# A change to a kernel

A Trainium2 kernel in raw Bass. Each change is traced through the code before it is run; then its result is given, and at the end why.

## The inputs

From the reference program:

~~~python
D_MODEL = 1024
BATCH = 1
SEQ = 512
DEPTH = 2
DEC_BATCH = 1
DEC_SEQ = 256
PAST_LEN = 128
HEAD_DIM = 64
N_ATT_HEADS = 8
N_KV_HEADS = 2
ATT_WIDTH = N_ATT_HEADS * HEAD_DIM
KV_WIDTH = N_KV_HEADS * HEAD_DIM
WINDOW = 128
BLOCK = 128
ROT_DIM = HEAD_DIM // 4
ROPE_THETA = 500000.0
MLSTM_WIDTH = D_MODEL - ATT_WIDTH
N_MLSTM_HEADS = 4
MLSTM_HEAD_DIM = MLSTM_WIDTH // N_MLSTM_HEADS
CHUNK = 128
CONV_WIDTH = 3
MIX_WIDTH = ATT_WIDTH + MLSTM_WIDTH
OFF_AQ = 0
OFF_AK = OFF_AQ + ATT_WIDTH
OFF_AV = OFF_AK + KV_WIDTH
OFF_MQ = OFF_AV + KV_WIDTH
OFF_MK = OFF_MQ + MLSTM_WIDTH
OFF_MV = OFF_MK + MLSTM_WIDTH
OFF_MO = OFF_MV + MLSTM_WIDTH
OFF_G = OFF_MO + MLSTM_WIDTH
N_GATE_COLS = 4 * N_MLSTM_HEADS
IN_WIDTH = OFF_G + N_GATE_COLS
N_MEM = 256
N_X_HEADS = 4
X_HEAD_DIM = D_MODEL // N_X_HEADS
N_EXPERTS = 16
N_GROUPS = 4
EXPERTS_PER_GROUP = N_EXPERTS // N_GROUPS
TOP_K = 2
D_FF_EXPERT = 512
MOE_BLOCK = 128
ALPHA = (2.0 * DEPTH) ** 0.25
BETA = (8.0 * DEPTH) ** -0.25
~~~

The reference program's inputs, by name, type and shape:

~~~text
x_prompt: float32 [1, 512, 1024]
x_sample: float32 [1, 256, 1024]
mem_prompt: float32 [1, 256, 1024]
mem_sample: float32 [1, 256, 1024]
w_in: float32 [2, 1024, 2832]
gate_bias: float32 [2, 16]
conv_w: float32 [2, 3, 1024]
conv_b: float32 [2, 1024]
attn_sink: float32 [2, 8]
attn_norm_g: float32 [2, 512]
mlstm_norm_g: float32 [2, 512]
w_out: float32 [2, 1024, 1024]
ln1_g: float32 [2, 1024]
ln1_b: float32 [2, 1024]
wq_mem: float32 [2, 1024, 1024]
wkv_mem: float32 [2, 1024, 2048]
wo_mem: float32 [2, 1024, 1024]
ln2_g: float32 [2, 1024]
ln2_b: float32 [2, 1024]
router_w: float32 [1024, 16]
router_bias: float32 [16]
w_gate: float32 [2, 16, 1024, 512]
w_up: float32 [2, 16, 1024, 512]
w_down: float32 [2, 16, 512, 1024]
ln3_g: float32 [2, 1024]
ln3_b: float32 [2, 1024]
~~~

## The kernel

This version passes the check below. Parts that the changes do not touch are left out, as marked.

~~~python
from contextlib import ExitStack
import numpy as np
import concourse.bass as bass
from concourse import mybir
F32 = mybir.dt.float32
I32 = mybir.dt.int32
U32 = mybir.dt.uint32
ALU = mybir.AluOpType
ACT = mybir.ActivationFunctionType
AX = mybir.AxisListType
P = 128
DEPTH = 2
D = 1024
KD = D // P
SEQS = (512, 256)
T = sum(SEQS)
NC = T // P
CHUNKS = tuple(n // P for n in SEQS)
BASE = (0, CHUNKS[0])
SEQ_OF = tuple(s for s in range(2) for _ in range(CHUNKS[s]))
HD = 64
NH = 8
NKV = 2
GRP = NH // NKV
ATT = NH * HD
# ... lines 26 to 31 left out
OFF_K, OFF_MQ, OFF_MK, OFF_MV, OFF_MO, OFF_G = 512, 768, 1280, 1792, 2304, 2816
NG = 16
NMEM = 256
# ... lines 35 to 37 left out
NE = 16
# ... lines 39 to 41 left out
BLOCKS = (2 * T - NE) // P + NE
XBLOCKS = BLOCKS + 1
ALPHA = (2.0 * DEPTH) ** 0.25
NEG = -1e30
SLOTS = 3
FAR = 1.0e6
C_ID, C_STRICT, C_ONES, C_MASK = 0, 128, 256, 384
# ... lines 49 to 56 left out
C_ALL = C_IOTA + XBLOCKS
# ... lines 58 to 90 left out
GROUP_ORDER = [(c, n) for c in range(NC) for n in range(NKV)]
STREAM = ([("cv", 4 + j, s) for j in range(4) for s in range(2)] + [("cv", j, s) for j in range(4) for s in range(2)]
# ... lines 93 to 99 left out
def keys_of(c):
    s = SEQ_OF[c]
    lo, hi = max(c - 1, BASE[s]), min(c + 1, BASE[s] + CHUNKS[s] - 1)
    return lo, hi - lo + 1, (lo - c + 1) * P
def tile_plan():
    place, used, turn = {}, [0] * 8, {}
    def add(key, banks):
        b = banks[turn.get(banks, 0) % len(banks)]
        turn[banks] = turn.get(banks, 0) + 1
        place[key] = (b, used[b])
# ... lines 110 to 118 stand in the diff
    for k in ("gi", "gf", "gs", "kt0", "kt1"):
        add((k,), every)
    for c in range(NC):
        add(("qt", c), every)
    add(("cw",), every)
    add(("zt",), every)
# ... lines 125 to 185 left out
    for c in range(NC):
        for h in range(2):
            add(("x3", c, h), (0, 1, 2, 3))
# ... lines 189 to 196 stand in the diff
    ("mem", ("mt", KD - 1)), ("wk0", ("km", 3)), ("wk1", ("km", KD - 1)), ("wv0", ("vm", 2 * MC - 1, 1)),
    ("wv1", ("vm", 2 * MC - 1, 1)), ("wq0", ("qx", 3, 1)), ("wq1", ("qx", KD - 1, 1)),
# ... lines 199 to 204 stand in the diff
                  stop_after=None):
    slots_x = nc.dram_tensor("slots_x", [XBLOCKS * P, D], F32).ap()
    slots_y = nc.dram_tensor("slots_y", [XBLOCKS * P, D], F32).ap()
    with ExitStack() as ctx:
        def sb(name, cols, dt=F32):
            return ctx.enter_context(nc.sbuf_tensor(name, [P, cols], dt))
        def sem(name):
            s = ctx.enter_context(nc.semaphore(name))
            return s
        layer_sems = []
        def lsem(name):
            s = sem(name)
            layer_sems.append(s)
            return s
        banks = [ctx.enter_context(nc.psum_tensor(f"bank{i}", [P, 512], F32)) for i in range(8)]
# ... lines 220 to 222 left out
        xT = xt_t[:, :].rearrange("p (k t) -> p k t", k=KD)
# ... lines 224 to 230 left out
        cst = sb("constants", C_ALL)
        gmix = sb("mixer_norm_gains", D)
        esc = sb("silu_exp", 512)
# ... lines 234 to 237 left out
        rbias = sb("router_bias_rows", NE)
# ... lines 239 to 242 left out
        ident = cst[:, C_ID:C_ID + P]
# ... lines 244 to 246 left out
        def unit_view(name, cols, k=KD):
            s = UNIT[name] % SLOTS
            return ring[:, s * 4096:s * 4096 + k * cols].rearrange("p (k n) -> p k n", k=k)
# ... lines 250 to 265 left out
        lng = z[:, 0:D]
        lnb = z[:, D:2 * D]
        xb = xt_t[:, 0:1024]
        xbT = xt_t[:, 1024:2048].rearrange("p (k t) -> p k t", k=KD)
        gact = xt_t[:, 2048:2560]
# ... lines 271 to 276 stand in the diff
            r_at[0] += n
            return a if dt == F32 else a.bitcast(dt)
        NS_ = NC * NE
# ... lines 280 to 283 left out
        r_cmp, r_be, r_bei = rt(XBLOCKS * NE), rt(XBLOCKS), rt(XBLOCKS, I32)
        r_nbi = rt(1, I32)
        r_slots, gw = rt(2 * NC), rt(2 * NC)
        slot_ids = rt(2 * NC, I32)
# ... lines 288 to 295 stand in the diff
        drained = [lsem(f"drained{b}") for b in range(8)]
        unit_loaded = [lsem(f"unit_loaded{s}") for s in range(SLOTS)]
        rows_loaded = lsem("layer_rows_loaded")
# ... lines 299 to 323 left out
        x_ready = lsem("x_ready")
# ... lines 325 to 329 left out
        x_loaded = lsem("block_x_loaded")
# ... lines 331 to 335 left out
        g_filled = lsem("block_gate_filled")
        g_ready = lsem("block_silu_ready")
        u_filled = lsem("block_up_filled")
# ... lines 339 to 341 left out
        y_filled = lsem("block_y_filled")
# ... lines 343 to 347 left out
        def tile_filled(eng, key):
            b, use = TILES[key]
            eng.wait_ge(filled[b], use + 1)
        def tile_drained(eng, key):
            b, use = TILES[key]
            eng.wait_ge(drained[b], use + 1)
        def bank_of(key):
            return banks[TILES[key][0]]
        def drain_sem(key):
            return drained[TILES[key][0]]
        def sw_at(g, d, n, sc, lo, hi):
            if d == 0:
                o = sum(n - q for q in range(sc)) + lo - sc
            else:
                o = sum(q + 1 for q in range(sc)) + lo
            o = (g % 2) * 2 * SW_DIR + d * SW_DIR + o * P
# ... lines 364 to 409 stand in the diff
                        src = w[l].rearrange("(k p) n -> p k n", p=P)[:, :, off:off + 512]
# ... lines 411 to 418 stand in the diff
                    sp.wait_ge(scattered, l * (16 * 2 * NC) + 16 * 2 * NC)
                    sp.dma_start(xb, slots_x[0:P, :]).then_inc(x_loaded, 16)
                    gs, us, ds = 2, 0, 1
                    with sp.Fori(0, n_blocks) as b:
                        e = sp.value_load(r_bei[0:1, bass.ds(b, 1)], min_val=0, max_val=NE - 1)
                        wv = ring[:, gs * 4096:(gs + 1) * 4096].rearrange("p (k n) -> p k n", k=KD)
                        sp.wait_ge(g_filled, b + 1)
                        sp.dma_start(wv, w_gate[l, e].rearrange("(k p) n -> p k n", p=P)).then_inc(g_loaded, 16)
                        wv = ring[:, us * 4096:(us + 1) * 4096].rearrange("p (k n) -> p k n", k=KD)
                        sp.wait_ge(u_filled, b + 1)
                        sp.dma_start(wv, w_up[l, e].rearrange("(k p) n -> p k n", p=P)).then_inc(u_loaded, 16)
                        sp.wait_ge(xT_filled, 2 * b + 2)
                        sp.dma_start(xb, slots_x.rearrange("(b p) d -> b p d", p=P)[b + 1]).then_inc(x_loaded, 16)
# ... lines 432 to 437 stand in the diff
                    m = 0
                    for g, (h, s) in enumerate(ML_GROUPS):
                        for sc in range(CHUNKS[s]):
                            for d in range(2):
                                pool.wait_ge(d_exp, m + 1)
                                diag = dec[:, d, 0:P] if d == 0 else dec[:, d, sc * P:(sc + 1) * P]
                                sign = 1 if d == 0 else -1
                                nc.gpsimd.affine_select(out=diag, in_=diag, compare_op=ALU.is_ge, fill=0.0, base=0,
                                                        pattern=[[sign, P]], channel_multiplier=-sign).then_inc(d_masked, 1)
                                m += 1
                    pool.wait_ge(ids_ready, 1)
                    pool.wait_ge(zeros_stored, 64)
                    for a in range(2):
                        for c in range(NC):
                            nc.gpsimd.indirect_dma_start(
                                slots_x[:, :], bass.IndirectOffsetOnAxis(ap=slot_ids[:, a * NC + c:a * NC + c + 1].bitcast(U32), axis=0),
                                x[:, c, :], None).then_inc(scattered, 16)
                    n_blocks = pool.value_load(r_nbi[0:1, 0:1], min_val=1, max_val=BLOCKS)
                    pool.wait_ge(y_stored, 16 * n_blocks + 16)
                    pool.sem_inc(all_stored, 1)
                    pool.wait_ge(all_stored, 1)
                    for c in range(NC):
                        for a in range(2):
                            nc.gpsimd.indirect_dma_start(
                                gath[:, a, c, :], None, slots_y[:, :],
                                bass.IndirectOffsetOnAxis(ap=slot_ids[:, a * NC + c:a * NC + c + 1].bitcast(U32), axis=0)).then_inc(gathered[c], 16)
                @block.scalar
                def _(act):
                    steps = [0]
                    def step(ins):
                        steps[0] += 1
                        ins.then_inc(act_done, 1)
                        act.wait_ge(act_done, steps[0])
# ... lines 471 to 476 left out
                        return nc.scalar.activation(out, out, ACT.Exp, scale=-0.5)
                    def drain_copy(key, out, cols, parts=P):
# ... lines 479 to 495 stand in the diff
                                             bank_of(("q", c))[:, :].rearrange("p (t j d) -> p t j d", j=GRP, t=NKV),
                                             ACT.Copy).then_inc(drain_sem(("q", c)), 1)
# ... lines 498 to 500 left out
                    tile_filled(act, ("gs",))
                    step(nc.scalar.activation(rows[:, 0, 512:T], bank_of(("gs",))[0:8, 0:256], ACT.Copy))
                    nc.scalar.activation(rows[:, 1, 512:T], bank_of(("gs",))[0:8, 256:512], ACT.Copy).then_inc(drain_sem(("gs",)), 1)
# ... lines 504 to 510 left out
                    for c in range(NC):
                        key = ("qt", c)
                        tile_filled(act, key)
                        nc.scalar.activation(qT[:, :, c * P:(c + 1) * P],
                                             bank_of(key)[:, :].rearrange("p (j t) -> p j t", j=GRP), ACT.Copy).then_inc(drain_sem(key), 1)
# ... lines 516 to 519 left out
                    def stream_tile(key):
                        if key[0] == "cv":
                            i = STREAM.index(key)
                            n = SEQS[key[2]]
                            lo = BASE[key[2]] * P
# ... lines 525 to 532 stand in the diff
                            tile_filled(act, key)
                            nc.scalar.activation(va[:, key[1], :, 0:MD], bank_of(key)[:, :].rearrange("p (h d) -> p h d", h=MH),
                                                 ACT.Copy).then_inc(drain_sem(key), 1)
# ... lines 536 to 541 stand in the diff
                        w = slot_tiles(i)
                        for half in range(2):
                            if i:
                                for j in (2 * half, 2 * half + 1):
                                    key = ("pt", i - 1, j)
                                    n = keys_of(GROUP_ORDER[i - 1][0])[1] * P
                                    tile_filled(act, key)
                                    nc.scalar.activation(ptb[:, j, 0:n], bank_of(key)[:, 0:n], ACT.Copy).then_inc(drain_sem(key), 1)
# ... lines 550 to 565 left out
                    for c in range(NC):
                        last = nc.scalar.activation(esc[:, :], y[:, c, 0:ATT], ACT.Square, accum_out=st[:, 20 + c:21 + c])
                        step(last)
                    rstd(st[:, 20:26], st[:, 20:26], 6, 1.0 / ATT, eps_rms).then_inc(att_rs, 1)
                    own(att_rs)
                    for c in range(NC):
                        key = ("yt", c, 0)
                        tile_filled(act, key)
                        nc.scalar.activation(xT[:, 0:4, c * P:(c + 1) * P],
                                             bank_of(key)[:, :].rearrange("p (k t) -> p k t", k=4), ACT.Copy).then_inc(drain_sem(key), 1)
                        tile_drained(act, key)
                    m, last_st = 0, None
                    for g in range(9):
                        if g < 8:
                            h, s = ML_GROUPS[g]
                            n = CHUNKS[s]
                            for d in range(2):
                                key = ("rb", g, d)
                                tile_filled(act, key)
                                nc.scalar.activation(rbc[:, d, 0:n * P], bank_of(key)[:, 0:n * P], ACT.Copy).then_inc(drain_sem(key), 1)
# ... lines 586 to 612 left out
                    for c in range(NC):
                        key = ("yt", c, 1)
                        tile_filled(act, key)
                        nc.scalar.activation(xT[:, 4:8, c * P:(c + 1) * P],
                                             bank_of(key)[:, :].rearrange("p (k t) -> p k t", k=4), ACT.Copy).then_inc(drain_sem(key), 1)
                        tile_drained(act, key)
                    def load_ln(i, g_, b_):
                        act.dma_start(lng, g_[l].partition_broadcast(P)).then_inc(ln_rows_loaded[i], 16)
                        act.dma_start(lnb, b_[l].partition_broadcast(P)).then_inc(ln_rows_loaded[i], 16)
                    def ln_scale(i):
                        act.wait_ge(ln_var, i + 1)
                        c = 40 + 2 * (i % 2)
                        rstd(st[:, c + 1:c + 2], st[:, c + 1:c + 2], 1, 1.0, eps_ln).then_inc(ln_rstd, 1)
                        own(ln_rstd)
# ... lines 627 to 630 left out
                    act.wait_ge(x_ready, NC)
# ... lines 632 to 639 left out
                    for c in range(NC):
                        for h in range(2):
                            key = ("x2", c, h)
                            tile_filled(act, key)
                            nc.scalar.activation(xT[:, 4 * h:4 * h + 4, c * P:(c + 1) * P],
                                                 bank_of(key)[:, :].rearrange("p (k t) -> p k t", k=4), ACT.Copy).then_inc(drain_sem(key), 1)
# ... lines 646 to 650 left out
                    def cross_tail(cp):
                        for m in range(0, 4, 2):
                            key = ("ox", cp, m)
                            tile_filled(act, key)
                            nc.scalar.activation(xT[:, 2 * m:2 * m + 2, cp * 256:(cp + 1) * 256],
                                                 bank_of(key)[:, :].rearrange("p (k t) -> p k t", k=2), ACT.Copy).then_inc(drain_sem(key), 1)
# ... lines 657 to 661 left out
                    for i in range(12):
# ... lines 663 to 666 left out
                        for h in range(2):
                            o = 50 + 8 * (i % 2)
                            last = nc.scalar.activation(xp[:, i % 2, h * NMEM:(h + 1) * NMEM], bank_of(key)[:, h * NMEM:(h + 1) * NMEM],
# ... lines 670 to 673 left out
                            else:
                                last.then_inc(drain_sem(key), 1)
                                tile_drained(act, key)
                        if i:
# ... lines 678 to 682 left out
                            nc.scalar.activation(xpt[:, 2 * hp:2 * hp + 2, :, (c % 2) * P:(c % 2 + 1) * P],
                                                 bank_of(key)[:, :].rearrange("p (h m t) -> p h m t", h=2, m=MC),
                                                 ACT.Copy).then_inc(drain_sem(key), 1)
# ... lines 686 to 691 left out
                    nc.scalar.activation(xpt[:, 2 * hp:2 * hp + 2, :, P:2 * P],
                                         bank_of(key)[:, :].rearrange("p (h m t) -> p h m t", h=2, m=MC),
                                         ACT.Copy).then_inc(drain_sem(key), 1)
# ... lines 695 to 698 left out
                    act.wait_ge(x_ready, 2 * NC)
                    load_ln(2, ln3_g, ln3_b)
                    for c in range(NC):
                        key = ("x3", c, 0)
                        tile_filled(act, key)
                        nc.scalar.activation(xT[:, 0:4, c * P:(c + 1) * P],
                                             bank_of(key)[:, :].rearrange("p (k t) -> p k t", k=4), ACT.Copy).then_inc(drain_sem(key), 1)
                        tile_drained(act, key)
                    tile_filled(act, ("rt",))
                    nc.scalar.activation(r_s, bank_of(("rt",))[:, 0:NS_], ACT.Exp, scale=-1.0).then_inc(drain_sem(("rt",)), 1)
                    act.wait_ge(ids_ready, 1)
                    n_blocks = act.value_load(r_nbi[0:1, 0:1], min_val=1, max_val=BLOCKS)
                    act.sem_inc(g_ready, 1)
                    act.sem_inc(yl_ready, 1)
                    act.sem_inc(y_stored, 16)
                    def block_xT():
                        nc.scalar.activation(xbT[:, 0:4, :], banks[0][:, :].rearrange("p (k t) -> p k t", k=4), ACT.Copy)
# ... lines 716 to 721 stand in the diff
                        act.wait_ge(h_done, b + 1)
                        act.wait_ge(g_filled, b + 2)
                        nc.scalar.activation(gact, banks[2][:, :], ACT.Silu).then_inc(g_ready, 1)
# ... lines 725 to 727 left out
                        nc.scalar.activation(hbT, banks[4][:, :].rearrange("p (k t) -> p k t", k=4), ACT.Copy).then_inc(hT_ready, 1)
                        act.wait_ge(y_stored, 16 * b + 16)
                        act.wait_ge(y_filled, 2 * b + 2)
                        nc.scalar.activation(yb[:, 0:512], banks[5][:, :], ACT.Copy).then_inc(yl_ready, 1)
# ... lines 732 to 739 stand in the diff
                    def step(ins):
                        steps[0] += 1
                        ins.then_inc(dve_done, 1)
                        dve.wait_ge(dve_done, steps[0])
# ... lines 744 to 747 left out
                    v = nc.vector
                    def drain_xT(key, c):
                        tile_filled(dve, key)
# ... lines 751 to 758 stand in the diff
                        key = ("kvg", c)
                        tile_filled(dve, key)
                        v.tensor_copy(kv[:, c, :], bank_of(key)[:, 0:256])
                        v.tensor_tensor(gts[:, c * NG:(c + 1) * NG].rearrange("p (g d h) -> p d g h", g=2, d=2),
                                        bank_of(key)[:, 256:272].rearrange("p (d g h) -> p d g h", g=2, d=2),
                                        gbias[:, :].rearrange("p (d g h) -> p d g h", g=2, d=2), ALU.add).then_inc(drain_sem(key), 1)
                        tile_drained(dve, key)
                    tile_drained(dve, ("kvg", NC - 1))
# ... lines 767 to 786 left out
                    for key, lo, n in ((("kt0",), 0, 512), (("kt1",), 512, 256)):
                        tile_filled(dve, key)
                        v.tensor_copy(kT[:, lo:lo + n], bank_of(key)[:, 0:n]).then_inc(drain_sem(key), 1)
                        tile_drained(dve, key)
                    tile_filled(dve, ("cw",))
                    v.tensor_copy(cwb[:, :], bank_of(("cw",))[:, 0:32]).then_inc(drain_sem(("cw",)), 1)
# ... lines 793 to 812 left out
                    v.tensor_copy(thr[:, :], bank_of(("zt",))[:, 48:96]).then_inc(drain_sem(("zt",)), 1)
                    tile_drained(dve, ("zt",))
                    def conv_finish(i):
                        _, j, s = STREAM[i]
# ... lines 817 to 821 left out
                        v.scalar_tensor_tensor(out=c_, in0=c_, scalar=1.0 if j < 4 else float(MD) ** -0.5, in1=esc[:, 0:n],
                                               op0=ALU.mult, op1=ALU.mult).then_inc(cv_used, 1)
                        own(cv_used)
                    def stream_tile(key):
                        i = STREAM.index(key)
                        if key[0] == "cv":
                            _, j, s = key
# ... lines 829 to 836 left out
                            v.scalar_tensor_tensor(out=c_[:, 0:n - 1], in0=ps[:, 1:n], scalar=tap[2], in1=c_[:, 0:n - 1],
                                                   op0=ALU.mult, op1=ALU.add).then_inc(drain_sem(key), 1)
# ... lines 839 to 848 left out
                    for i in range(13):
# ... lines 850 to 857 left out
                        if i < 12:
                            c, n = GROUP_ORDER[i]
                            _, nb, m0 = keys_of(c)
# ... lines 861 to 865 left out
                            for j in range(GRP):
                                key = ("sc", i, j)
                                tile_filled(dve, key)
                                v.scalar_tensor_tensor(out=probs[:, j, 0:nk], in0=bank_of(key)[:, 0:nk], scalar=HD ** -0.5,
                                                       in1=cst[:, C_MASK + m0:C_MASK + m0 + nk], op0=ALU.mult,
                                                       op1=ALU.add).then_inc(drain_sem(key), 1)
# ... lines 872 to 945 left out
                    def ln_stats(i, c):
                        o = 40 + 2 * (i % 2)
                        b = st[:, 70:82]
                        v.bn_stats(b[:, 0:6], x[:, c, 0:512])
                        step(v.bn_stats(b[:, 6:12], x[:, c, 512:D]))
                        v.bn_aggr(st[:, o:o + 2], b).then_inc(ln_var, 1)
                        own(ln_var)
                    def ln_apply(i, c):
                        o = 40 + 2 * (i % 2)
                        dve.wait_ge(ln_rows_loaded[i // NC], 32)
                        dve.wait_ge(ln_rstd, i + 1)
                        step(v.scalar_tensor_tensor(out=x[:, c, :], in0=x[:, c, :], scalar=st[:, o:o + 1], in1=lng,
                                                    op0=ALU.subtract, op1=ALU.mult))
                        v.scalar_tensor_tensor(out=x[:, c, :], in0=x[:, c, :], scalar=st[:, o + 1:o + 2], in1=lnb,
                                               op0=ALU.mult, op1=ALU.add).then_inc(x_ready, 1)
                        own(x_ready)
# ... lines 962 to 975 left out
                    def cross_max(i):
# ... lines 977 to 980 left out
                        v.tensor_scalar(st[:, o:o + 2], st[:, o:o + 2], -float(XD) ** -0.5, None, ALU.mult).then_inc(xm_ready, 1)
# ... lines 982 to 992 left out
                    for i in range(12):
# ... lines 994 to 996 left out
                        if i % 4 == 3:
                            cp = i // 4
                            for mm in (1, 3):
                                key = ("ox", cp, mm)
                                tile_filled(dve, key)
                                v.tensor_copy(xT[:, 2 * mm:2 * mm + 2, cp * 256:(cp + 1) * 256],
                                              bank_of(key)[:, :].rearrange("p (k t) -> p k t", k=2)).then_inc(drain_sem(key), 1)
# ... lines 1004 to 1009 left out
                    for c in range(NC):
                        drain_xT(("x3", c, 1), c)
# ... lines 1012 to 1037 left out
                    v.tensor_tensor(m_, m_, r_gr.unsqueeze(2).broadcast_to([P, 24, 4]), ALU.mult).then_inc(mask_ready, 1)
# ... lines 1039 to 1047 left out
                    v.tensor_copy(r_tot, bank_of(key)[:, NS_:2 * NS_]).then_inc(drain_sem(key), 1)
# ... lines 1049 to 1070 left out
                    for a, s_ in ((0, sa), (1, sb_)):
                        step(v.tensor_tensor(by_chunk(r_t1), by_chunk(r_slot), s_.unsqueeze(2).broadcast_to([P, NC, NE]), ALU.is_equal))
                        step(v.tensor_tensor(r_t1, r_t1, r_w, ALU.mult))
                        step(v.tensor_reduce(gw[:, a * NC:(a + 1) * NC], by_chunk(r_t1), AX.X, ALU.add))
                    v.tensor_copy(slot_ids, r_slots)
                    cmp_ = r_cmp[:, :].rearrange("p (b e) -> p b e", e=NE)
                    shape = [P, XBLOCKS, NE]
                    step(v.tensor_tensor(cmp_, cst[:, C_IOTA:C_IOTA + XBLOCKS].unsqueeze(2).broadcast_to(shape),
                                         r_end.unsqueeze(1).broadcast_to(shape), ALU.is_ge))
                    step(v.tensor_reduce(r_be, cmp_, AX.X, ALU.add))
# ... lines 1081 to 1086 stand in the diff
                    dve.sem_inc(yr_ready, 1)
                    with dve.Fori(0, n_blocks) as b:
                        dve.wait_ge(g_ready, b + 2)
                        dve.wait_ge(u_filled, b + 2)
                        v.tensor_tensor(hb, gact, banks[3][:, :], ALU.mult).then_inc(h_done, 1)
# ... lines 1092 to 1106 stand in the diff
                        b, use = TILES[key]
                        if use:
                            pe.wait_ge(drained[b], use)
                        return banks[b]
                    def done(ins, key):
# ... lines 1112 to 1118 stand in the diff
                            ins = pe.transpose(ps[:, k * P:(k + 1) * P], source(k), ident)
                        done(ins, key)
                    def product(key, n, lhs, rhs, ks=KD):
                        ps = take(key)
# ... lines 1123 to 1133 stand in the diff
                        product(("kvg", c), 272, lambda k: xT[:, k, c * P:(c + 1) * P], lambda k: wv[:, k, :])
                    unit_ready("q")
                    wv = unit_view("q", 512)
                    for c in range(NC):
                        product(("q", c), 512, lambda k: xT[:, k, c * P:(c + 1) * P], lambda k: wv[:, k, :])
                    tile_drained(pe, ("kvg", NC - 1))
                    def gate_cols(c, g):
                        return gts[:, c * NG + 8 * g:c * NG + 8 * g + 8]
# ... lines 1142 to 1172 left out
                    def stream_tile(key):
                        if key[0] == "cv":
                            _, j, s = key
# ... lines 1176 to 1188 left out
                    for i in range(13):
                        w = slot_tiles(i)
                        def turn_probs(j):
                            c, _ = GROUP_ORDER[i - 1]
# ... lines 1193 to 1207 left out
                        if i < 12:
                            c, n = GROUP_ORDER[i]
                            k0, nb, _ = keys_of(c)
# ... lines 1211 to 1218 left out
                        if i:
                            c, n = GROUP_ORDER[i - 1]
                            k0, nb, _ = keys_of(c)
# ... lines 1222 to 1265 left out
                    for c in range(NC):
                        pe.wait_ge(y_ml, 7 if SEQ_OF[c] == 0 else 8)
# ... lines 1268 to 1294 left out
                    for c in range(NC):
                        pe.wait_ge(x_ready, c + 1)
# ... lines 1297 to 1357 left out
                    for c in range(NC):
                        pe.wait_ge(x_ready, NC + c + 1)
                        for h in range(2):
# ... lines 1361 to 1366 stand in the diff
                        for k in range(KD):
                            ins = pe.matmul(ps[:, c * NE:(c + 1) * NE], xT[:, k, c * P:(c + 1) * P], rw[:, k, :],
                                            start=(k == 0), stop=(k == KD - 1))
# ... lines 1370 to 1372 left out
                    pe.matmul(ps[:, 0:NS_], cst[:, C_STRICT:C_STRICT + P], r_m, start=True, stop=True)
                    done(pe.matmul(ps[:, NS_:2 * NS_], cst[:, C_ONES:C_ONES + P], r_m, start=True, stop=True), ("rank",))
                    pe.wait_ge(ids_ready, 1)
                    n_blocks = pe.value_load(r_nbi[0:1, 0:1], min_val=1, max_val=BLOCKS)
                    pe.sem_inc(g_filled, 1)
# ... lines 1378 to 1385 stand in the diff
                                q = 4 * h + k
                                ins = pe.transpose(banks[h][:, k * P:(k + 1) * P], xb[:, q * P:(q + 1) * P], ident)
                            ins.then_inc(xT_filled, 1)
# ... lines 1389 to 1391 left out
                    pe.wait_ge(x_loaded, 16)
                    turn_block()
                    with pe.Fori(0, n_blocks) as b:
# ... lines 1395 to 1399 left out
                        ins.then_inc(g_filled, 1)
# ... lines 1401 to 1404 left out
                        ins.then_inc(u_filled, 1)
                        pe.wait_ge(x_loaded, 16 * b + 32)
# ... lines 1407 to 1414 left out
                        pe.wait_ge(yr_ready, b + 1)
                        for h in range(2):
                            for k in range(4):
# ... lines 1418 to 1432 stand in the diff
def kernel(**inputs):
    import concourse.bacc as _bacc
    from concourse.bass_utils import run_bass_kernel_spmd as _run
# ... lines 1436 to 1447 left out
~~~

## The check

Each version is built for the chip and then run in the instruction-level simulator with its race detector on. The run must end, and the outputs must be finite and agree with the reference within bounds. A version can fail by a data race, a semaphore race, a deadlock, NaN or inf, wrong values, a read of memory that it has not written, or a refusal by the build. The simulator fills memory that was never written with NaN and refuses most reads of bytes that still belong to an earlier tile.

## Change 1, to the kernel above

~~~diff
--- before.py
+++ after.py
@@ -110,9 +110,6 @@
         used[b] += 1
     every = tuple(range(8))
     for c in range(NC):
-        for h in range(2):
-            add(("xt", c, h), every)
-    for c in range(NC):
         add(("kvg", c), every)
     for c in range(NC):
         add(("q", c), every)
@@ -189,8 +186,12 @@
         if c == NC - 1:
             add(("rt",), (4,))
     add(("rank",), (5,))
-    return place, used
-TILES, TILE_USES = tile_plan()
+    before_experts = list(used)
+    for c in range(NC):
+        for h in range(2):
+            add(("xn", c, h), every)
+    return place, before_experts
+TILES, USES_BEFORE_EXPERTS = tile_plan()
 UNITS = [
     ("kvg", ("kvg", NC - 1)), ("q", ("q", NC - 1)), ("mk", ("cv", 7, 1)), ("mq", ("cv", 3, 1)),
     ("mv", ("v", NC - 1)), ("mo", ("o", NC - 1)), ("wo0", ("wo", NC - 1, 1)), ("wo1", ("wo", NC - 1, 1)),
@@ -199,6 +200,8 @@
     ("wx0", ("wx", NC - 1, 1)), ("wx1", ("wx", NC - 1, 1)),
 ]
 UNIT = {name: n for n, (name, _) in enumerate(UNITS)}
+AHEAD = SLOTS
+assert DEPTH == 2 and [name for name, _ in UNITS[:AHEAD]] == ["kvg", "q", "mk"]
 def build_program(nc, x_prompt, x_sample, mem_prompt, mem_sample, w_in, gate_bias, conv_w, conv_b, attn_sink,
                   attn_norm_g, mlstm_norm_g, w_out, ln1_g, ln1_b, wq_mem, wkv_mem, wo_mem, ln2_g, ln2_b,
                   router_w, router_bias, w_gate, w_up, w_down, ln3_g, ln3_b, consts, y_prompt, y_sample,
@@ -271,6 +274,7 @@
         hb = xt_t[:, 2560:3072]
         hbT = xt_t[:, 3072:3584].rearrange("p (k t) -> p k t", k=4)
         yb = xt_t[:, 3584:4608]
+        zero_rows = y[:, NC - 1, ATT:D]
         r_at = [0]
         def rt(n, dt=F32):
             a = y_t[:, r_at[0]:r_at[0] + n]
@@ -288,8 +292,14 @@
         gath = mix[:, 0:2 * NC * D].rearrange("p (a c d) -> p a c d", a=2, c=NC)
         scattered = sem("slots_scattered")
         gathered = [sem(f"outputs_gathered{c}") for c in range(NC)]
-        start_loaded = sem("start_loaded")
-        start_made = sem("start_made")
+        consts_loaded = sem("constants_loaded")
+        x_in = [sem(f"x_loaded{i}") for i in range(3)]
+        router_loaded = sem("router_loaded")
+        ahead = [sem(f"unit_loaded_ahead{n}") for n in range(AHEAD)]
+        start_turned = sem("x_turned")
+        start_left = sem("x_left_taken")
+        start_right = sem("x_right_taken")
+        zeros_made = sem("zeros_made")
         zeros_stored = sem("zeros_stored")
         out_stored = sem("out_stored")
         filled = [lsem(f"filled{b}") for b in range(8)]
@@ -364,46 +374,68 @@
             return mix[:, o:o + (hi - lo) * P]
         def sel_rows(r):
             return cst[0:8, C_SEL + r * P:C_SEL + (r + 1) * P]
+        def load_ahead(sp, layer):
+            src = w_in[layer].rearrange("(k p) n -> p k n", p=P)
+            v = unit_view("kvg", 272)
+            sp.dma_start(v[:, :, 0:256], src[:, :, OFF_K:OFF_K + 256]).then_inc(ahead[0], 16)
+            sp.dma_start(v[:, :, 256:272], src[:, :, OFF_G:OFF_G + NG]).then_inc(ahead[0], 16)
+            for n, off in ((1, 0), (2, OFF_MK)):
+                v = unit_view(UNITS[n][0], 512)
+                for h in range(2):
+                    sp.dma_start(v[:, 4 * h:4 * h + 4, :], src[:, 4 * h:4 * h + 4, off:off + 512]).then_inc(ahead[n], 16)
+        X_PARTS = ((0, 2), (2, 2), (4, 2))
         with nc.Block() as start:
             @start.sync
             def _(sp):
-                sp.dma_start(cst[:, :], consts).then_inc(start_loaded, 16)
-                sp.dma_start(x[:, 0:4, :], x_prompt[0].rearrange("(c p) d -> p c d", p=P)).then_inc(start_loaded, 16)
-                sp.dma_start(x[:, 4:6, :], x_sample[0].rearrange("(c p) d -> p c d", p=P)).then_inc(start_loaded, 16)
+                sp.dma_start(cst[:, :], consts).then_inc(consts_loaded, 16)
+                xp_src = x_prompt[0].rearrange("(c p) d -> p c d", p=P)
+                for i, src in enumerate((xp_src[:, 0:2, :], xp_src[:, 2:4, :], x_sample[0].rearrange("(c p) d -> p c d", p=P))):
+                    sp.dma_start(x[:, 2 * i:2 * i + 2, :], src).then_inc(x_in[i], 16)
+                load_ahead(sp, 0)
                 sp.dma_start(rw_t[:, :].rearrange("p (k e) -> p k e", k=KD),
-                             router_w.rearrange("(k p) e -> p k e", p=P)).then_inc(start_loaded, 16)
-                sp.dma_start(rbias[:, :], router_bias.partition_broadcast(P)).then_inc(start_loaded, 16)
-                sp.wait_ge(start_loaded, 5 * 16)
+                             router_w.rearrange("(k p) e -> p k e", p=P)).then_inc(router_loaded, 16)
+                sp.dma_start(rbias[:, :], router_bias.partition_broadcast(P)).then_inc(router_loaded, 16)
             @start.gpsimd
             def _(pool):
-                nc.gpsimd.memset(esc[:, :], 0.0).then_inc(start_made, 1)
+                nc.gpsimd.memset(zero_rows, 0.0).then_inc(zeros_made, 1)
+            @start.tensor
+            def _(pe):
+                pe.wait_ge(consts_loaded, 16)
+                for c in range(NC):
+                    if c % 2 == 0:
+                        pe.wait_ge(x_in[c // 2], 16)
+                    for h in range(2):
+                        if c >= 4:
+                            pe.wait_ge((start_left, start_right)[h], c - 3)
+                        for k in range(4):
+                            ins = pe.transpose(banks[2 * (c % 4) + h][:, k * P:(k + 1) * P],
+                                               x[:, c, (4 * h + k) * P:(4 * h + k + 1) * P], ident)
+                        ins.then_inc(start_turned, 1)
             @start.scalar
             def _(act):
-                act.wait_ge(start_made, 1)
-                for slots in (slots_x, slots_y):
-                    for h in range(2):
-                        act.dma_start(slots.rearrange("(b p) (h d) -> p b h d", p=P, h=2)[:, :, h, :],
-                                      esc[:, :].unsqueeze(1).broadcast_to([P, XBLOCKS, 512])).then_inc(zeros_stored, 16)
+                for c in range(NC):
+                    act.wait_ge(start_turned, 2 * c + 1)
+                    nc.scalar.activation(xT[:, 0:4, c * P:(c + 1) * P],
+                                         banks[2 * (c % 4)][:, :].rearrange("p (k t) -> p k t", k=4), ACT.Copy).then_inc(start_left, 1)
+            @start.vector
+            def _(dve):
+                for c in range(NC):
+                    dve.wait_ge(start_turned, 2 * c + 2)
+                    nc.vector.tensor_copy(xT[:, 4:8, c * P:(c + 1) * P],
+                                          banks[2 * (c % 4) + 1][:, :].rearrange("p (k t) -> p k t", k=4)).then_inc(start_right, 1)
         with nc.Fori(0, DEPTH) as l:
             with nc.Block() as block:
                 @block.sync
                 def _(sp):
                     def load_unit(name, last, n):
                         s = n % SLOTS
-                        if n >= SLOTS:
-                            tile_filled(sp, UNITS[n - SLOTS][1])
-                        if name == "kvg":
-                            v = unit_view(name, 272)
-                            src = w_in[l].rearrange("(k p) n -> p k n", p=P)
-                            sp.dma_start(v[:, :, 0:256], src[:, :, OFF_K:OFF_K + 256]).then_inc(unit_loaded[s], 16)
-                            sp.dma_start(v[:, :, 256:272], src[:, :, OFF_G:OFF_G + NG]).then_inc(unit_loaded[s], 16)
-                            return
+                        tile_filled(sp, UNITS[n - SLOTS][1])
                         if name == "mem":
                             v = ring[:, s * 4096:(s + 1) * 4096].rearrange("p (m d) -> p m d", m=2 * MC)
                             sp.dma_start(v[:, 0:MC, :], mem_prompt[0].rearrange("(m p) d -> p m d", p=P)).then_inc(unit_loaded[s], 16)
                             sp.dma_start(v[:, MC:2 * MC, :], mem_sample[0].rearrange("(m p) d -> p m d", p=P)).then_inc(unit_loaded[s], 16)
                             return
-                        w, off = {"q": (w_in, 0), "mk": (w_in, OFF_MK), "mq": (w_in, OFF_MQ), "mv": (w_in, OFF_MV),
+                        w, off = {"mq": (w_in, OFF_MQ), "mv": (w_in, OFF_MV),
                                   "mo": (w_in, OFF_MO), "wo0": (w_out, 0), "wo1": (w_out, 512), "wk0": (wkv_mem, 0),
                                   "wk1": (wkv_mem, 512), "wv0": (wkv_mem, 1024), "wv1": (wkv_mem, 1536),
                                   "wq0": (wq_mem, 0), "wq1": (wq_mem, 512), "wx0": (wo_mem, 0), "wx1": (wo_mem, 512)}[name]
@@ -411,8 +443,15 @@
                         v = unit_view(name, 512)
                         for h in range(2):
                             sp.dma_start(v[:, 4 * h:4 * h + 4, :], src[:, 4 * h:4 * h + 4, :]).then_inc(unit_loaded[s], 16)
-                    for n, (name, last) in enumerate(UNITS):
+                    for n, (name, last) in enumerate(UNITS[AHEAD:], AHEAD):
                         load_unit(name, last, n)
+                        if n == AHEAD + 1:
+                            sp.wait_ge(zeros_made, 1)
+                            with sp.Fori(l, 1):
+                                for slots in (slots_x, slots_y):
+                                    for h in range(2):
+                                        sp.dma_start(slots.rearrange("(b p) (h d) -> p b h d", p=P, h=2)[:, :, h, :],
+                                                     zero_rows.unsqueeze(1).broadcast_to([P, XBLOCKS, 512])).then_inc(zeros_stored, 16)
                     sp.wait_ge(ids_ready, 1)
                     n_blocks = sp.value_load(r_nbi[0:1, 0:1], min_val=1, max_val=BLOCKS)
                     tile_filled(sp, UNITS[-1][1])
@@ -432,6 +471,16 @@
                         wv = ring[:, ds * 4096:(ds + 1) * 4096].rearrange("p (k n) -> p k n", k=4)
                         sp.wait_ge(y_filled, 2 * b + 1)
                         sp.dma_start(wv, w_down[l, e].rearrange("(k p) n -> p k n", p=P)).then_inc(d_loaded, 16)
+                    with sp.Fori(l, DEPTH - 1) as before:
+                        sp.wait_ge(g_filled, n_blocks + 1)
+                        sp.wait_ge(u_filled, n_blocks + 1)
+                        sp.wait_ge(y_filled, 2 * n_blocks + 1)
+                        load_ahead(sp, before + 1)
+                    with sp.Fori(DEPTH - 1, l + 1):
+                        for c in range(NC):
+                            out = (y_prompt, y_sample)[SEQ_OF[c]]
+                            sp.wait_ge(x_ready, 2 * NC + c + 1)
+                            sp.dma_start(out[0].rearrange("(c p) d -> c p d", p=P)[c - BASE[SEQ_OF[c]]], x[:, c, :]).then_inc(out_stored, 16)
                 @block.gpsimd
                 def _(pool):
                     nc.gpsimd.memset(va[:, :, :, MD:MD + 1], 1.0).then_inc(ones_made, 1)
@@ -479,17 +528,12 @@
                         tile_filled(act, key)
                         nc.scalar.activation(out, bank_of(key)[0:parts, 0:cols], ACT.Copy).then_inc(drain_sem(key), 1)
                         tile_drained(act, key)
+                    act.preload_act_table_set("natural_log_exp_and_others")
                     for dst, src in ((gbias[:, :], gate_bias), (sink[:, :], attn_sink), (gmix[:, 0:ATT], attn_norm_g),
                                      (gmix[:, ATT:D], mlstm_norm_g)):
                         act.dma_start(dst, src[l].partition_broadcast(P)).then_inc(rows_loaded, 16)
                     act.dma_start(z[0:24, 0:P], conv_w[l].rearrange("t (j p) -> (t j) p", p=P)).then_inc(taps_loaded, 16)
                     act.dma_start(z[24:32, 0:P], conv_b[l].rearrange("(j p) -> j p", p=P)).then_inc(taps_loaded, 16)
-                    for c in range(NC):
-                        key = ("xt", c, 0)
-                        tile_filled(act, key)
-                        nc.scalar.activation(xT[:, 0:4, c * P:(c + 1) * P],
-                                             bank_of(key)[:, :].rearrange("p (k t) -> p k t", k=4), ACT.Copy).then_inc(drain_sem(key), 1)
-                        tile_drained(act, key)
                     for c in range(NC):
                         tile_filled(act, ("q", c))
                         nc.scalar.activation(y[:, c, 0:ATT].rearrange("p (j t d) -> p t j d", j=GRP, t=NKV),
@@ -525,8 +569,6 @@
                             tile_drained(act, key)
                             if i:
                                 act.wait_ge(cv_used, i)
-                            else:
-                                act.wait_ge(zeros_stored, 64)
                             nc.scalar.activation(esc[:, 0:n], conv[:, key[1], lo:lo + n], ACT.Exp, scale=-1.0).then_inc(cv_exp, 1)
                             own(cv_exp)
                         elif key[0] == "v":
@@ -536,6 +578,8 @@
                             tile_drained(act, key)
                         else:
                             tile_filled(act, key)
+                            if key[1] == NC - 1:
+                                act.wait_ge(zeros_stored, 64)
                             nc.scalar.activation(y[:, key[1], ATT:D], bank_of(key)[:, :], ACT.Exp, scale=-1.0).then_inc(drain_sem(key), 1)
                             tile_drained(act, key)
                     for i in range(13):
@@ -716,6 +760,7 @@
                         nc.scalar.activation(xbT[:, 4:8, :], banks[1][:, :].rearrange("p (k t) -> p k t", k=4),
                                              ACT.Copy).then_inc(xT_ready, 1)
                         own(xT_ready)
+                    act.preload_act_table(ACT.Silu)
                     act.wait_ge(xT_filled, 2)
                     block_xT()
                     with act.Fori(0, n_blocks) as b:
@@ -732,8 +777,16 @@
                         act.wait_ge(yl_ready, b + 2)
                         act.wait_ge(yr_ready, b + 2)
                         act.dma_start(slots_y.rearrange("(b p) d -> b p d", p=P)[b], yb).then_inc(y_stored, 16)
-                    for c in range(NC):
-                        ln_scale(12 + c)
+                    act.preload_act_table_set("natural_log_exp_and_others")
+                    for c in range(NC + 1):
+                        if c < NC:
+                            ln_scale(12 + c)
+                        if c:
+                            key = ("xn", c - 1, 0)
+                            tile_filled(act, key)
+                            nc.scalar.activation(xT[:, 0:4, (c - 1) * P:c * P],
+                                                 bank_of(key)[:, :].rearrange("p (k t) -> p k t", k=4), ACT.Copy).then_inc(drain_sem(key), 1)
+                            tile_drained(act, key)
                 @block.vector
                 def _(dve):
                     steps = [0]
@@ -751,8 +804,6 @@
                         v.tensor_copy(xT[:, 4:8, c * P:(c + 1) * P],
                                       bank_of(key)[:, :].rearrange("p (k t) -> p k t", k=4)).then_inc(drain_sem(key), 1)
                         tile_drained(dve, key)
-                    for c in range(NC):
-                        drain_xT(("xt", c, 1), c)
                     v.memset(rows[:, 7, :], 1.0)
                     dve.wait_ge(rows_loaded, 4 * 16)
                     for c in range(NC):
@@ -1081,6 +1132,9 @@
                     v.tensor_scalar(r_bei, r_be, float(NE - 1), None, ALU.min)
                     v.tensor_copy(r_nbi, r_end[:, NE - 1:NE]).then_inc(ids_ready, 1)
                     own(ids_ready)
+                    dve.wait_ge(scattered, l * (16 * 2 * NC) + 16 * 2 * NC)
+                    for c in range(NC):
+                        step(v.tensor_scalar(x[:, c, :], x[:, c, :], ALPHA, None, ALU.mult))
                     dve.wait_ge(ids_ready, 1)
                     n_blocks = dve.value_load(r_nbi[0:1, 0:1], min_val=1, max_val=BLOCKS)
                     dve.sem_inc(h_done, 1)
@@ -1092,15 +1146,17 @@
                         dve.wait_ge(y_stored, 16 * b + 16)
                         dve.wait_ge(y_filled, 2 * b + 3)
                         v.tensor_copy(yb[:, 512:D], banks[6][:, :]).then_inc(yr_ready, 1)
-                    for c in range(NC):
-                        dve.wait_ge(gathered[c], l * 32 + 32)
-                        ga, gb = gath[:, 0, c, :], gath[:, 1, c, :]
-                        step(v.tensor_scalar(ga, ga, gw[:, c:c + 1], None, ALU.mult))
-                        step(v.scalar_tensor_tensor(out=ga, in0=gb, scalar=gw[:, NC + c:NC + c + 1], in1=ga, op0=ALU.mult, op1=ALU.add))
-                        step(v.scalar_tensor_tensor(out=x[:, c, :], in0=x[:, c, :], scalar=ALPHA, in1=ga, op0=ALU.mult, op1=ALU.add))
-                        ln_stats(2 * NC + c, c)
-                        ln_apply(2 * NC + c, c)
-                    dve.wait_ge(x_ready, 3 * NC)
+                    for c in range(NC + 1):
+                        if c < NC:
+                            dve.wait_ge(gathered[c], l * 32 + 32)
+                            xc = x[:, c, :]
+                            for a in range(2):
+                                step(v.scalar_tensor_tensor(out=xc, in0=gath[:, a, c, :], scalar=gw[:, a * NC + c:a * NC + c + 1],
+                                                            in1=xc, op0=ALU.mult, op1=ALU.add))
+                            ln_stats(2 * NC + c, c)
+                            ln_apply(2 * NC + c, c)
+                        if c:
+                            drain_xT(("xn", c - 1, 1), c - 1)
                 @block.tensor
                 def _(pe):
                     def take(key):
@@ -1112,7 +1168,10 @@
                         ins.then_inc(filled[TILES[key][0]], 1)
                     def unit_ready(name):
                         n = UNIT[name]
-                        pe.wait_ge(unit_loaded[n % SLOTS], 32 * (n // SLOTS + 1))
+                        if n < AHEAD:
+                            pe.wait_ge(ahead[n], l * 32 + 32)
+                        else:
+                            pe.wait_ge(unit_loaded[n % SLOTS], 32 * (n // SLOTS))
                     def turn4(key, source):
                         ps = take(key)
                         for k in range(4):
@@ -1123,11 +1182,6 @@
                         for k in range(ks):
                             ins = pe.matmul(ps[:, 0:n], lhs(k), rhs(k), start=(k == 0), stop=(k == ks - 1))
                         done(ins, key)
-                    for c in range(NC):
-                        for h in range(2):
-                            turn4(("xt", c, h), lambda k: x[:, c, (4 * h + k) * P:(4 * h + k + 1) * P])
-                    tile_drained(pe, ("xt", NC - 1, 0))
-                    tile_drained(pe, ("xt", NC - 1, 1))
                     unit_ready("kvg")
                     wv = unit_view("kvg", 272)
                     for c in range(NC):
@@ -1361,6 +1415,7 @@
                             turn4(("x3", c, h), lambda k: x[:, c, (4 * h + k) * P:(4 * h + k + 1) * P])
                     tile_drained(pe, ("x3", NC - 1, 0))
                     tile_drained(pe, ("x3", NC - 1, 1))
+                    pe.wait_ge(router_loaded, 32)
                     ps = take(("rt",))
                     rw = rw_t[:, :].rearrange("p (k e) -> p k e", k=KD)
                     for c in range(NC):
@@ -1378,8 +1433,7 @@
                     pe.sem_inc(u_filled, 1)
                     pe.sem_inc(y_filled, 1)
                     for bk in range(7):
-                        if TILE_USES[bk]:
-                            pe.wait_ge(drained[bk], TILE_USES[bk])
+                        pe.wait_ge(drained[bk], USES_BEFORE_EXPERTS[bk])
                     def turn_block():
                         for h in range(2):
                             for k in range(4):
@@ -1418,15 +1472,17 @@
                                 ins = pe.matmul(banks[5 + h][:, :], hbT[:, k, :], wd[:, k, 512 * h:512 * h + 512],
                                                 start=(k == 0), stop=(k == 3))
                             ins.then_inc(y_filled, 1)
+                    for c in range(NC):
+                        pe.wait_ge(x_ready, 2 * NC + c + 1)
+                        for h in range(2):
+                            turn4(("xn", c, h), lambda k: x[:, c, (4 * h + k) * P:(4 * h + k + 1) * P])
             for s in layer_sems:
                 nc.sync.sem_clear(s)
             nc.all_engine_barrier()
         with nc.Block() as end:
             @end.sync
             def _(sp):
-                sp.dma_start(y_prompt[0].rearrange("(c p) d -> p c d", p=P), x[:, 0:4, :]).then_inc(out_stored, 16)
-                sp.dma_start(y_sample[0].rearrange("(c p) d -> p c d", p=P), x[:, 4:6, :]).then_inc(out_stored, 16)
-                sp.wait_ge(out_stored, 32)
+                sp.wait_ge(out_stored, 16 * NC)
 _INS = ["x_prompt", "x_sample", "mem_prompt", "mem_sample", "w_in", "gate_bias", "conv_w", "conv_b", "attn_sink",
         "attn_norm_g", "mlstm_norm_g", "w_out", "ln1_g", "ln1_b", "wq_mem", "wkv_mem", "wo_mem", "ln2_g", "ln2_b",
         "router_w", "router_bias", "w_gate", "w_up", "w_down", "ln3_g", "ln3_b"]
~~~

### Trace

1. The diff in order.
   - tile_plan: "xt" tiles go; twelve "xn" tiles come last; the second return value is now the counts before them.
   - AHEAD = 3: units kvg, q and mk.
   - zero_rows is the right half of y chunk 5.
   - start_loaded and start_made are split into many non-layer semaphores.
   - load_ahead is added. The start block now transposes x into xT over 8 banks.
   - SP: the first three unit loads go; the zero stores arrive in Fori(l, 1), the next-layer load in Fori(l, DEPTH-1), the output stores in Fori(DEPTH-1, l+1).
   - ACT: xt copies go; the zeros_stored wait moves to tile "o" 5; preloads and xn copies are added.
   - DVE: x is scaled by ALPHA early; the final combine changes; xn drains are added.
   - PE: ahead waits, a router_loaded wait, xn transposes. The end block waits 16*NC.

2. Start block, x arrival. x_in[i] gets one 16 per transfer, and PE waits at c = 0, 2, 4 on x_in[0], [1], [2]. Parts 0 and 1 are prompt chunks 0-3; part 2 is the sample, chunks 4-5. PE also waits `consts_loaded, 16`, so ident is loaded before the first transpose.

3. Start block, banks. Chunk c uses banks 2*(c%4)+h: c=0 takes 0,1; c=3 takes 6,7; c=4 reuses 0,1; c=5 reuses 2,3. At c=4 PE waits start_left >= 1 and start_right >= 1, the copies of chunk 0; at c=5 it waits 2. ACT waits 2c+1 and DVE 2c+2, matching PE's increments h=0 then h=1. The readers use even and odd banks separately, so no bank is shared by two engines at once.

4. Does layer 0 meet unfinished start copies? Nobody waits for start_left 6, while kvg products read xT and write banks 0-5. The order rests on the end of the start Block. The prior version needed that boundary too: DVE used cst and x and ACT used cst although only SP had waited on start_loaded. Whether it also retires ACT and DVE writes is not printed for Block; the loop barrier is described as drain plus wait. No printed line shows a fault, but this stays a residual risk.

5. Removed start waits. rw_t and rbias were covered by start_loaded. PE now waits `router_loaded, 32` before the rt product, and two DMAs give 32. DVE's rbias use belongs to the scores that come from r_s, which ACT fills after rt is filled, so that wait reaches it through the data. The exact DVE line is left out.

6. Zeros. Pool memsets zero_rows and increments zeros_made. SP waits 1, then issues four DMAs of 16: 64. At l=1 Fori(1, 1) makes no trip and the count stays 64. The first printed writer of those bytes is the Exp into y[:, 5, ATT:D], now after `act.wait_ge(zeros_stored, 64)`; "q" writes only 0:ATT. Pool's scatters wait 64 as before, and slots_y stores follow ACT's wait. Is there a cycle? SP needs only ("q", 5) before the stores, and that does not need "o". esc no longer feeds a DMA, so dropping its wait is sound.

7. Unit counts. n=3 waits unit_loaded[0] >= 32*(3//3) = 32, its first pair of DMAs this layer. n=16 gives 160, the fifth load on slot 1. ahead[n] receives 32 per layer and is not in layer_sems; PE waits 32, then 64. Layer-1 increments come only after PE has used layer 0's, so the wait cannot be met by the wrong load.

8. load_ahead at the layer end overwrites ring slots 0, 1, 2, which hold up, down and gate weights. g_filled starts at 1 by sem_inc and ends at n+1; u_filled likewise; y_filled ends at 2n+1. SP waits for exactly these, so every matmul that read the ring has completed. Fori(l, 1) runs at l=0 with before+1 = 1, and not at l=1. Then n=3 still waits ("kvg", 5) before rewriting slot 0.

9. Early scale. DVE writes x after `scattered >= l*192 + 192`. Each layer has 12 scatters of 16, 192, and the semaphore is cumulative. DMA reads of x are then over; PE's x3 reads were finished by DVE's drain of ("x3", 5, 1). The later adds give ALPHA*x + gw_a*gath_a + gw_b*gath_b, the same sum in another order. gw[:, a*NC + c] matches both old columns.

10. xn banks. take waits drained at USES_BEFORE_EXPERTS for the first use of a bank, which was met before the experts. Could PE overwrite a bank that the experts' readers still hold? PE first waits x_ready 2*NC+1. DVE produces that after gathered, Pool gathers after y_stored 16*n+16, and ACT stores after yl_ready and yr_ready of the last block. Banks 2 to 6 are therefore read out. Banks 0 and 1 are copied by block_xT, ahead of the copy that increments yl_ready, which ACT waits for before the last store, if the omitted call stands in the loop; the loop's printed last line is that store. Closed by the x_ready chain.

11. xT overlay. xn copies overwrite xb, xbT, gact, hb, hbT and yb. The last yb store is complete by Pool's y_stored wait, and PE's expert reads precede its xn transposes. The extra xb load was consumed under `x_loaded, 16*b+32`.

12. Tail deadlock? For c=0 DVE does stats, ACT rstd, DVE apply. For c=1 DVE applies chunk 1 before draining xn 0; ACT does ln_scale(13), then xn 0. PE fills xn 0 after x_ready 13. Reuse eight tiles later needs drains four chunks back. The last trip, c=6, drains chunk 5 only. No engine waits on a later product.

13. Round robin. Twelve fewer "every" tiles shift banks by four: kvg 0-5, q 6,7,0-3. Placement and waits both come from TILES, and distances inside "every" are unchanged. Later fixed groups are partly left out, so their new neighbours are not verified.

14. Outputs. In layer 1 SP waits x_ready 12+c+1 and stores each chunk: six times 16 = 96, and the end waits 96. x_ready is cleared only after the Block. The removed DVE wait on 3*NC is covered by own(x_ready); both xn readers wait for their drains before the barrier.

15. New calls. preload_act_table and preload_act_table_set have no printed definition; the Trainium skill describes table loads and names `natural_log_exp_and_others`, with which their arguments agree. Dynamic Fori bounds already occur with n_blocks; a loop making no trip does not.

16. No certain fault is found. The riskiest new access is the first layer's read of xT and rewrite of banks after the start copies, closed by the Block boundary; next is PE rewriting expert banks, closed by `pe.wait_ge(x_ready, 2 * NC + c + 1)`. The forecast is a pass, with a race at the start boundary the chief alternative.

Verdict before the run: it passes the check (chance of passing: 79 in 100).

### Result

The version failed with a semaphore race.

~~~text
SemaphoreRace: The program ends on core 0 but no engine of the core is ordered after these semaphore increments. Wait for each on core 0 before the program ends (a plain Pool drain also waits for Pool's own DMAs):
  semaphore $112 unit_loaded_ahead0: SP (I-398) (incremented it to 80), SP (I-399) (incremented it to 96)
  semaphore $113 unit_loaded_ahead1: SP (I-400) (incremented it to 80), SP (I-401) (incremented it to 96)
  semaphore $114 unit_loaded_ahead2: SP (I-402) (incremented it to 80), SP (I-403) (incremented it to 96)
  semaphore $120 out_stored: SP (I-412) (incremented it to 112), SP (I-414) (incremented it to 128), SP (I-416) (incremented it to 144), 2 more, and last SP (I-422) (incremented it to 192)
~~~

## Trying a fix

The message leaves each `unit_loaded_ahead` semaphore's increments to 80 and 96, and `out_stored`'s from 112 to 192, unordered at the end. Start plus one next-layer load gives only 64; one output pass gives 96. Hence `sp.Fori(l, DEPTH - 1)` ran again at l = 1, and `sp.Fori(DEPTH - 1, l + 1)` ran at l = 0: equal bounds still make one trip. Layer 0's stores already satisfy the end wait of 96. `sp.Fori(l, 1)` has the same slip: layer 1 would store overwritten `zero_rows`. Later waited SP transfers likely kept it off the list. A repair needs no empty loops and a wait for every transfer. Zero stores fit the start block; in-range loads and per-layer stores can run unconditionally.

~~~diff
--- before.py
+++ after.py
@@ -396,4 +396,9 @@
                              router_w.rearrange("(k p) e -> p k e", p=P)).then_inc(router_loaded, 16)
                 sp.dma_start(rbias[:, :], router_bias.partition_broadcast(P)).then_inc(router_loaded, 16)
+                sp.wait_ge(zeros_made, 1)
+                for slots in (slots_x, slots_y):
+                    for h in range(2):
+                        sp.dma_start(slots.rearrange("(b p) (h d) -> p b h d", p=P, h=2)[:, :, h, :],
+                                     zero_rows.unsqueeze(1).broadcast_to([P, XBLOCKS, 512])).then_inc(zeros_stored, 16)
             @start.gpsimd
             def _(pool):
@@ -446,11 +451,4 @@
                     for n, (name, last) in enumerate(UNITS[AHEAD:], AHEAD):
                         load_unit(name, last, n)
-                        if n == AHEAD + 1:
-                            sp.wait_ge(zeros_made, 1)
-                            with sp.Fori(l, 1):
-                                for slots in (slots_x, slots_y):
-                                    for h in range(2):
-                                        sp.dma_start(slots.rearrange("(b p) (h d) -> p b h d", p=P, h=2)[:, :, h, :],
-                                                     zero_rows.unsqueeze(1).broadcast_to([P, XBLOCKS, 512])).then_inc(zeros_stored, 16)
                     sp.wait_ge(ids_ready, 1)
                     n_blocks = sp.value_load(r_nbi[0:1, 0:1], min_val=1, max_val=BLOCKS)
@@ -472,14 +470,13 @@
                         sp.wait_ge(y_filled, 2 * b + 1)
                         sp.dma_start(wv, w_down[l, e].rearrange("(k p) n -> p k n", p=P)).then_inc(d_loaded, 16)
-                    with sp.Fori(l, DEPTH - 1) as before:
-                        sp.wait_ge(g_filled, n_blocks + 1)
-                        sp.wait_ge(u_filled, n_blocks + 1)
-                        sp.wait_ge(y_filled, 2 * n_blocks + 1)
-                        load_ahead(sp, before + 1)
-                    with sp.Fori(DEPTH - 1, l + 1):
-                        for c in range(NC):
-                            out = (y_prompt, y_sample)[SEQ_OF[c]]
-                            sp.wait_ge(x_ready, 2 * NC + c + 1)
-                            sp.dma_start(out[0].rearrange("(c p) d -> c p d", p=P)[c - BASE[SEQ_OF[c]]], x[:, c, :]).then_inc(out_stored, 16)
+                    sp.wait_ge(g_filled, n_blocks + 1)
+                    sp.wait_ge(u_filled, n_blocks + 1)
+                    sp.wait_ge(y_filled, 2 * n_blocks + 1)
+                    load_ahead(sp, DEPTH - 1)
+                    for c in range(NC):
+                        out = (y_prompt, y_sample)[SEQ_OF[c]]
+                        sp.wait_ge(x_ready, 2 * NC + c + 1)
+                        sp.dma_start(out[0].rearrange("(c p) d -> c p d", p=P)[c - BASE[SEQ_OF[c]]], x[:, c, :]).then_inc(out_stored, 16)
+                    sp.wait_ge(out_stored, l * (16 * NC) + 16 * NC)
                 @block.gpsimd
                 def _(pool):
@@ -1483,5 +1480,7 @@
             @end.sync
             def _(sp):
-                sp.wait_ge(out_stored, 16 * NC)
+                for s in ahead:
+                    sp.wait_ge(s, 32 * (DEPTH + 1))
+                sp.wait_ge(out_stored, DEPTH * 16 * NC)
 _INS = ["x_prompt", "x_sample", "mem_prompt", "mem_sample", "w_in", "gate_bias", "conv_w", "conv_b", "attn_sink",
         "attn_norm_g", "mlstm_norm_g", "w_out", "ln1_g", "ln1_b", "wq_mem", "wkv_mem", "wo_mem", "ln2_g", "ln2_b",
~~~

All bodies now have fixed counts: `zeros_stored` reaches 64, each `ahead` semaphore 96 and `out_stored` 192, and each total is waited for. Layer 0's outputs are finished before layer 1 rewrites `x` or the outputs; layer 1's values stand. The spare final load stays in range and follows the last expert reads. New costs are redundant transfers. A hidden fault in the start handover, left-out bank neighbours or table preloads remains the chief risk. Chance of passing: 80 in 100.

The patched version passed the check.

The pass agrees with the cause, which rests on the counts in the message: the patch makes every trip intended and waits for its transfers. No hunk was tested alone and nothing ran on a chip. The patch cures it but adds order: SP waits for the output stores in both layers, and layer 0's stores and the final `load_ahead` are redundant. The zero stores now precede the "mq" and "mv" loads.

## Why change 1 failed

The rule: the body of a `Fori` whose bounds are equal on entry still ran once. It comes from the counts in the message. Before the change no loop bounds served as a layer condition: zero and output stores stood in the start and end blocks, outside the layer loop, each waited for.

On a chip, if the loop branches likewise, the failing program may end before its final stores land, since the Trainium skill gives a DMA's full semaphore count as the sign that its data landed.

The trace in hindsight. Step 6 went wrong first, by the rule above: "At l=1 Fori(1, 1) makes no trip and the count stays 64". Step 8 repeated it ("and not at l=1"), and step 14 built on it with "six times 16 = 96".

Step 15 saw that "a loop making no trip does not" occur in the passing code, then left it unpursued. The printed block loops take `n_blocks` from a `value_load` with `min_val=1`, so none tests an empty range. Asking what one forced trip would do sets the totals of `ahead` and `out_stored` against their last waits, straight from the printed lines.

At the start boundary of step 4 nothing was added in the patched version: the order of the copies of ACT and DVE before the products still rests on the end of the start Block. Neither run reported a race there.

To carry over. When a `Fori` with equal bounds serves as a condition on the layer, do not assume that its body is skipped: count the semaphores with one forced trip and compare them with the last waits.
